# A change to a kernel

A Trainium2 kernel in raw Bass. Each change is traced through the code before it is run; then its result is given, and at the end why.

## The inputs

From the reference program:

~~~python
D_MODEL = 2048
BATCH = 1
SEQ = 256
DEPTH = 1
CHUNK = 64
MIX_WIDTH = D_MODEL
GLA_HEADS = 4
GLA_DV = MIX_WIDTH // 2 // GLA_HEADS
GLA_DK = GLA_DV // 2
GLA_GATE_RANK = 16
GLA_TAU = 16.0
RET_HEADS = 4
RET_DV = MIX_WIDTH // 2 // RET_HEADS
RET_DK = RET_DV
ROPE_BASE = 10000.0
PEER_HEADS = 8
PEER_NKEYS = 128
PEER_N = PEER_NKEYS * PEER_NKEYS
PEER_QDIM = 256
PEER_TOPK = 16
PEER_TOKEN_BLOCK = 128
LN_EPS = 1e-5
DEEPNORM_ALPHA = (2 * DEPTH) ** 0.25
DEEPNORM_BETA = (8 * DEPTH) ** -0.25
PROJ_SIZES = (GLA_HEADS * GLA_DK, GLA_HEADS * GLA_DK, GLA_HEADS * GLA_DV, GLA_HEADS * GLA_DV, GLA_GATE_RANK,
              RET_HEADS * RET_DK, RET_HEADS * RET_DK, RET_HEADS * RET_DV, RET_HEADS * RET_DV)
PROJ_COLS = sum(PROJ_SIZES)
VALUE_SLOTS = (2, 7)
kernel_name = "hybrid_gla_retention_peer_block"
_drawn_inputs = setup_inputs
def setup_inputs(seed: int = 0) -> dict:
    key = jax.random.key(seed)
    ks = jax.random.split(key, 16)
    f32 = jnp.float32
    def nrm(k, shape, scale):
        return jax.random.normal(k, shape, f32) * scale
    col_scale = jnp.concatenate([jnp.full((n,), DEEPNORM_BETA if i in VALUE_SLOTS else 1.0, f32)
                                 for i, n in enumerate(PROJ_SIZES)])
    return {
        "x": nrm(ks[0], (BATCH, SEQ, D_MODEL), 1.0),
        "w_in": nrm(ks[1], (DEPTH, D_MODEL, PROJ_COLS), D_MODEL ** -0.5) * col_scale,
        "w_gla_gate_up": nrm(ks[2], (DEPTH, GLA_GATE_RANK, GLA_HEADS * GLA_DK), GLA_GATE_RANK ** -0.5),
        "b_gla_gate": nrm(ks[3], (DEPTH, GLA_HEADS * GLA_DK), 0.1),
        "gla_norm_g": 1.0 + nrm(ks[4], (DEPTH, GLA_HEADS * GLA_DV), 0.02),
        "ret_norm_g": 1.0 + nrm(ks[5], (DEPTH, RET_HEADS * RET_DV), 0.02),
        "w_out": nrm(ks[6], (DEPTH, MIX_WIDTH, D_MODEL), MIX_WIDTH ** -0.5 * DEEPNORM_BETA),
        "ln1_g": 1.0 + nrm(ks[7], (DEPTH, D_MODEL), 0.02),
        "ln1_b": nrm(ks[8], (DEPTH, D_MODEL), 0.02),
        "w_peer_q": nrm(ks[9], (DEPTH, D_MODEL, PEER_HEADS * PEER_QDIM), D_MODEL ** -0.5),
        "peer_subkeys": nrm(ks[10], (DEPTH, PEER_HEADS, 2, PEER_NKEYS, PEER_QDIM // 2), (PEER_QDIM // 2) ** -0.5),
        "peer_u": nrm(ks[11], (DEPTH, PEER_N, D_MODEL), D_MODEL ** -0.5),
        "peer_v": nrm(ks[12], (DEPTH, PEER_N, D_MODEL), DEEPNORM_BETA),
        "ln2_g": 1.0 + nrm(ks[13], (DEPTH, D_MODEL), 0.02),
        "ln2_b": nrm(ks[14], (DEPTH, D_MODEL), 0.02),
    }
def setup_inputs(seed=0):
    import zlib
    import numpy as np
    out = dict(_drawn_inputs(seed))
    spreads = {}
    factors = {'gla_norm_g': 3.24, 'ret_norm_g': 3.302, 'ln2_g': 2.781, 'ln2_b': 2.788}
    for name, (base, spread) in spreads.items():
        noise = np.random.default_rng([zlib.crc32(name.encode()), seed]).standard_normal(out[name].shape)
        drawn = base * np.exp(spread * noise) if base else spread * noise
        out[name] = jnp.asarray(drawn.astype(out[name].dtype))
    for name, factor in factors.items():
        out[name] = (out[name] * factor).astype(out[name].dtype)
    return out
~~~

## The kernel

This version passes the check below. Parts that the changes do not touch are left out, as marked.

~~~python
import numpy as np
from contextlib import ExitStack
import concourse.bass as bass
from concourse import mybir
F32 = mybir.dt.float32
F32R = mybir.dt.float32r
U32 = mybir.dt.uint32
ALU = mybir.AluOpType
ACT = mybir.ActivationFunctionType
AX = mybir.AxisListType
P = 128
T, D = 256, 2048
TT, KT = T // P, D // P
# ... lines 14 to 16 left out
RH, RDK, RDV = 4, 256, 256
# ... lines 18 to 29 left out
A_END, V_END, B_END, O_END, Q_END = 6, 10, 14, 18, 22
STEPS = 8
VRING = 8
LEAD = 3
# ... lines 34 to 38 left out
def constants():
# ... lines 40 to 51 left out
    scale = np.float32(RDK ** -0.5)
# ... lines 53 to 57 left out
def build(nc, x, w_in, w_up, b_gate, gla_g, ret_g, w_out, ln1_g, ln1_b, w_q, subkeys, peer_u, peer_v,
          ln2_g, ln2_b, keep_c, mix_c, out):
    ctx = ExitStack()
    with ctx:
        sem = lambda name: ctx.enter_context(nc.semaphore(name))
        base = -(-nc.sbuf_base // 64) * 64
        K = 1024
        def at(name, off, shape, dt=F32):
            return nc.alloc_sbuf_tensor_at(name, shape, dt, offset=base + off)
        BIG, HT, WRK, CST = 0, 128 * K, 160 * K, 200 * K
        act_w = at("act_w", BIG, [P, 2, T // 4, P // 2, 4])
        xT = at("xT", HT, [P, 2, KT, T], F32R)
        xT_hi, xT_lo = xT[:, 0], xT[:, 1]
        raw = at("raw", BIG, [P, RING, 2 * COL])
        w_lo = at("w_lo", BIG, [P, RING, 2 * COL], F32R)
        w_hi = at("w_hi", BIG + 32 * K, [P, HI_RING, 2 * COL], F32R)
        proj_v = at("proj_v", BIG + 64 * K, [P, TT, 4 * COL])
        proj_n = at("proj_n", BIG + 96 * K, [P, 24, T])
        mixc = at("mixc", WRK, [P, sum(MIX.values())])
        x_sb = at("x_sb", WRK + 13 * K, [P, TT, D])
        o_sb = at("o_sb", WRK + 13 * K, [P, TT, D])
        gains = at("gains", BIG + 96 * K, [P, D])
        glr_raw = at("glr_raw", BIG + 80 * K, [P, KT, P])
        glr_hi = at("glr_hi", BIG + 64 * K, [P, KT, P], F32R)
        glr_lo = at("glr_lo", BIG + 72 * K, [P, KT, P], F32R)
        wup = at("wup", WRK + 37 * K, [P, GH * GDK])
        small = at("small", CST + 6656, [P, 200])
        keepc = at("keepc", CST + 1536, [P, sum(KEEP.values())])
        b_cum, lvl_e, k_out, a_gla = (at(n, BIG + (48 + 4 * i) * K, [P, 4, T]) for i, n in enumerate(("b_cum", "lvl_e", "k_out", "a_gla")))
        lvl_q, lvl_k = at("lvl_q", BIG + 120 * K, [P, 4, T]), at("lvl_k", BIG + 124 * K, [P, 4, T])
        q_in = at("q_in", WRK + 29 * K, [P, 4, T])
        a_far = at("a_far", WRK + 33 * K, [P, GH, P])
        q_far = at("q_far", WRK + 35 * K, [P, GH, 4, CH])
        a_ret = at("a_ret", BIG + 48 * K, [P, RH, 3, P])
# ... lines 92 to 101 stand in the diff
        scores = at("scores", BIG + 80 * K, [P, TT, 2 * PH, NK])
        cand = at("cand", BIG + 96 * K, [P, TT * PH, TOPK * TOPK])
        vals = at("vals", BIG + 112 * K, [P, TT, 2 * PH, TOPK])
        idx_u = at("idx_u", BIG + 114 * K, [P, TT, 2 * PH, TOPK], U32)
        idx_f = at("idx_f", BIG + 116 * K, [P, TT, PH, 2, TOPK])
        tops = at("tops", BIG + 118 * K, [P, TT * PH, TOPK])
        sel_u = at("sel_u", BIG + 119 * K, [P, TT * PH, TOPK], U32)
        sel_ab = at("sel_ab", BIG + 120 * K, [P, 2, TT * PH, TOPK], U32)
        sel_f = at("sel_f", BIG + 122 * K, [P, 2, TT * PH, TOPK])
        ijg = at("ijg", BIG + 124 * K, [P, 3, TT, P])
        u_raw = [at(f"u_raw{s}", off, [P, 4 * COL]) for s, off in enumerate((WRK, WRK + 8 * K, BIG + 64 * K))]
# ... lines 113 to 115 left out
        hot_j = at("hot_j", CST, [P, 4, P])
        hot_i = at("hot_i", CST + 2560, [P, 4, P])
        pick_ig = at("pick_ig", CST + 4608, [P, 2, T])
        cross_sb = [at("cross_early", CST + 2560, [P, T]), at("cross_late", CST + 6656, [P, T])]
        HALF = D // 2
        v_raw = at("v_raw", WRK, [P, VRING, HALF])
        v_lo = at("v_lo", WRK, [P, VRING, HALF], F32R)
        v_hi = at("v_hi", HT, [P, 4, HALF], F32R)
        m_hi = at("m_hi", CST + 2560, [P, 2, T], F32R)
        m_lo = at("m_lo", CST, [P, 2, T], F32R)
        v_hi4 = at("v_hi4", BIG + 32 * K, [P, 8, HALF], F32R)
        m_hi4, m_lo4 = at("m_hi4", BIG + 8 * K, [P, 4, T], F32R), at("m_lo4", BIG + 12 * K, [P, 4, T], F32R)
# ... lines 128 to 134 stand in the diff
                if k == name:
                    return tensor[:, off:off + n]
                off += n
        ident = cols(keepc, KEEP, "ident")
        iota = cols(keepc, KEEP, "iota")
        mc = lambda name: cols(mixc, MIX, name)
        bias4 = small[:, 0:4]
        stat6 = small[:, 8:8 + 96].rearrange("p (n s) -> p n s", s=6)
        mv = small[:, 104:136].rearrange("p (n s) -> p n s", s=2)
        rstd = small[:, 136:152]
# ... lines 145 to 149 left out
        glrT = at("glrT", CST + 4608, [P, T])
        ps = ctx.enter_context(nc.psum_tensor("ps", [P, 8, 512], F32))
        def bank(i, n=1):
            return ps[:, i:i + n, :].rearrange("p a b -> p (a b)")
        lvl_x = bank(6, 2)
        iota_ps = bank(6)[:, 0:P]
        pick = bank(2, 2).rearrange("p (n a) -> p n a", a=TOPK)
        def tile_w(half, il):
            return act_w[:, half, :, bass.ds(il, 1), :].rearrange("p q o t -> p q (o t)")
        def by_four(row):
            return row.rearrange("p (q t) -> p q t", t=4)
        def u_bank(i):
            return bank((0, 1, 7)[i % 3])
        def slot(j, f):
            return (4 * j + f) % UR
        keep_in, mix_in, glrw_in, wup_in = sem("keep_in"), sem("mix_in"), sem("glrw_in"), sem("wup_in")
        x_in = [sem(f"x_in{i}") for i in range(4)]
        x_half, raw_half, hi_half, lo_half = sem("x_half"), sem("raw_half"), sem("hi_half"), sem("lo_half")
        raw_in = [sem(f"raw_in{i}") for i in range(RING)]
        step_free, hi_done, lo_done, acc_free = sem("step_free"), sem("hi_done"), sem("lo_done"), sem("acc_free")
        tr_done, tr_hi, tr_lo = sem("tr_done"), sem("tr_hi"), sem("tr_lo")
        glrw_hi, glrw_lo, glr_done, glrT_done, logit_done = (sem(n) for n in ("glrw_hi", "glrw_lo", "glr_done", "glrT_done", "logit_done"))
        logsig_act, b_done, decay_act, decay_d, decay_done = (sem(n) for n in ("logsig_act", "b_done", "decay_act", "decay_d", "decay_done"))
        lvl_diff, lvl_exp, lvl_ready, lvl_mm, lvl_acc = (sem(n) for n in ("lvl_diff", "lvl_exp", "lvl_ready", "lvl_mm", "lvl_acc"))
# ... lines 174 to 181 stand in the diff
        ut_done, uhi_done, ulo_done, uparts_free, gelu_done, gelu_free = (
            sem(n) for n in ("ut_done", "uhi_done", "ulo_done", "uparts_free", "gelu_done", "gelu_free"))
        cross_done, u_sum = sem("cross_done"), sem("u_sum")
        iota_done, ones_done, hot_done, spread_mm, spread_free = sem("iota_done"), sem("ones_done"), sem("hot_done"), sem("spread_mm"), sem("spread_free")
        v_in = [sem(f"v_in{i}") for i in range(4)]
        v_hi_done, m_hi_done, v_lo_done, v_free, sum_done = sem("v_hi_done"), sem("m_hi_done"), sem("v_lo_done"), sem("v_free"), sem("sum_done")
        last_in, y_done, out_done = sem("last_in"), sem("y_done"), sem("out_done")
        ln_stat, ln_rstd = sem("ln_stat"), sem("ln_rstd")
        win = w_in[0]
        w_rows = lambda w, k: w[2 * k * P:2 * (k + 1) * P, :].rearrange("(k p) n -> p k n", p=P)
        wq_rows = w_q[0].rearrange("(q f l) n -> q l f n", q=4, f=KT)
        u_rows = peer_u[0].rearrange("(i b l) (q d) -> i q l b d", b=4, l=32, q=4)
        v_rows = peer_v[0].rearrange("(i j) d -> i j d", j=P)
        def raw_count(g):
            return 16 * (g + 1) if not isinstance(g, int) or g < O_END else 16 * O_END + 64 * (g + 1 - O_END)
        def used(g, k=STEPS - 1):
            return RING + STEPS * g + k + 1
# ... lines 199 to 202 left out
        def _(sp):
            def load_step(g, k, w, col):
                sp.wait_ge(step_free, STEPS * g + k + 1)
# ... lines 206 to 222 left out
            with nc.allow_non_contiguous_dma(reason="512 bias values, one channel a partition"):
                sp.dma_start(bias4, b_gate[0].rearrange("(h p) -> p h", p=P)).then_inc(wup_in, 16)
            load(1, win, GQ + COL)
            sp.dma_start(mixc[:], mix_c).then_inc(mix_in, 16)
            with sp.Fori(2, A_END) as g:
                load(g, win, RQ + (g - 2) * COL)
            for g in range(A_END, B_END):
                half, first = divmod(g - A_END, 4)
                load(g, win, (GV if first < 2 else RV) + 2 * COL * half + COL * (first % 2))
# ... lines 232 to 239 stand in the diff
                    sp.dma_start(gains[:, D // 2:], ret_g[0:1, :].to_broadcast([P, D // 2])).then_inc(gains_in, 16)
            with sp.Fori(B_END, O_END) as g:
                load(g, w_out[0], (g - B_END) * COL)
            sp.wait_ge(acc_free, freed(B_END + 1))
            sp.dma_start(sk_raw[:], subkeys[0].rearrange("h s k d -> k (h s) d")).then_inc(sk_in, 16)
            for g in range(O_END, Q_END):
                col = (g - O_END) * COL
                for k in range(STEPS):
                    sp.wait_ge(step_free, STEPS * g + k + 1)
                    for q in range(4):
# ... lines 250 to 259 stand in the diff
                    sp.dma_start(u_raw[s][32 * q:32 * q + 32, :].rearrange("p (b d) -> p b d", b=4),
                                 u_rows[bass.ds(i, 1), q].rearrange("i l b d -> l (i b) d")).then_inc(u_in[s], 16)
            load_u(0, 0)
            load_u(1, 1)
            for i in range(2, 9):
                if i == 8:
# ... lines 266 to 269 left out
            with sp.Fori(3, U_TWO // 3) as ii:
# ... lines 271 to 273 left out
            with sp.Fori(U_TWO // 2, P // 2) as ii:
# ... lines 275 to 277 left out
            sp.sem_inc(v_free, VRING)
            def load_v(i, s):
                sp.dma_start(v_raw[:, 2 * s:2 * s + 2, :].rearrange("p a b -> p (a b)"), v_rows[bass.ds(i, 1)].rearrange("i j d -> j (i d)")).then_inc(v_in[s], 16)
            for s in range(2):
                sp.wait_ge(ut_done, 4 * (P - 1) + 4 * s)
                load_v(s, s)
# ... lines 284 to 293 stand in the diff
            sp.dma_start(ln2b_sb[:], ln2_b[0:1, :].to_broadcast([P, D])).then_inc(last_in, 16)
            for a in range(TT):
                for b in range(4):
                    c = slice(b * COL, (b + 1) * COL)
                    sp.wait_ge(y_done, 4 * a + b + 1)
                    sp.dma_start(out[0, a * P:(a + 1) * P, c], h1_again[:, a, c]).then_inc(out_done, 16)
# ... lines 300 to 305 stand in the diff
            def hi_steps(g, ks):
                for k in ks:
                    act.wait_ge(raw_in[k], raw_count(g))
                    act.wait_ge(step_free, used(g, k - HI_RING))
                    act.activation(w_hi[:, k % HI_RING, :], raw[:, k, :], ACT.Copy).then_inc(hi_done, 1)
            def evac_n(g, dst, tile):
                act.wait_ge(step_free, used(g))
                act.activation(dst[:, tile:tile + 4, :], bank(2 * (g % 2), 2).rearrange("p (a b) -> p a b", a=4), ACT.Copy).then_inc(acc_free, 1)
            def evac_t(g):
                act.wait_ge(step_free, used(g))
                act.activation(proj_v[:, :, (g - A_END) * COL:(g - A_END + 1) * COL], ps[:, 2 * (g % 2):2 * (g % 2) + 2, :], ACT.Copy).then_inc(acc_free, 1)
# ... lines 317 to 321 left out
            def level_exp(l):
                act.wait_ge(lvl_diff, l + 1)
                act.activation(lvl_e[:], lvl_e[:], ACT.Abs)
                act.drain()
                if l == 0:
                    act.wait_ge(lvl_free, 1)
                act.activation(lvl_x, lvl_e[:].rearrange("p h t -> p (h t)"), ACT.Exp, scale=-1.0).then_inc(lvl_exp, 1)
# ... lines 329 to 336 left out
            act.activation(w_hi[:, 0, 0:COL], raw[:, 0, 0:COL], ACT.Copy).then_inc(hi_half, 1)
            act.wait_ge(raw_in[0], 16)
            act.activation(w_hi[:, 0, COL:2 * COL], raw[:, 0, COL:2 * COL], ACT.Copy).then_inc(hi_done, 1)
# ... lines 340 to 345 left out
            act.activation(glr_hi[:], glr_raw[:], ACT.Copy).then_inc(glrw_hi, 1)
# ... lines 347 to 350 left out
            act.activation(glrT[0:RANK, :], bank(4)[0:RANK, 0:T], ACT.Copy).then_inc(glrT_done, 1)
# ... lines 352 to 356 left out
            act.drain()
            hi_steps(1, (7,))
            act.activation(lvl_q[:], lvl_e[:], ACT.Exp, scale=-1.0)
            act.drain()
            act.activation(lvl_k[:], lvl_q[:], ACT.Ln, bias=1.0).then_inc(logsig_act, 1)
# ... lines 362 to 370 left out
            for g in range(4, A_END + 1):
                hi_steps(g, (0,))
                level_exp(2 * g - 8)
                hi_steps(g, (1, 2, 3, 4))
                level_exp(2 * g - 7)
                hi_steps(g, (5, 6, 7))
            for g in range(A_END + 1, B_END):
                hi_steps(g, range(4))
                evac_t(g - 1) if g <= V_END else gate(g - 1)
                hi_steps(g, range(4, STEPS))
            for c in range(3):
                act_turn(act, 1, c)
                hi_steps(B_END, (c,))
            act_turn(act, 1, 3)
            gate(B_END - 1)
            for c in range(4, 8):
                hi_steps(B_END, (c - 1,))
                act_turn(act, 1, c)
            hi_steps(B_END, (7,))
            for g in range(B_END + 1, O_END):
                hi_steps(g, range(STEPS))
            hi_steps(O_END, range(4))
# ... lines 393 to 419 stand in the diff
                hi_steps(g, (0,))
                if g > O_END + 1:
                    evac_scores(g - O_END - 2)
                hi_steps(g, (1, 2, 3))
                evac_n(g - 1, qT, 4 * (g - 1 - O_END))
                hi_steps(g, range(4, STEPS))
            evac_scores(2)
            def u_high(ii, j, fs):
                for f in fs:
                    act.wait_ge(ut_done, ii * 24 + 4 * j + f + 1)
                    act.activation(u_hi[:, slot(j, f), :], u_t[:, slot(j, f), :], ACT.Copy).then_inc(uhi_done, 1)
            def cross(ii, j, late):
                act.wait_ge(uparts_free, ii * 24 + 4 * j + UR + 4)
                act.activation(cross_sb[late][:], u_bank(j)[:, T:2 * T], ACT.Copy).then_inc(cross_done, 1)
            def gelu(ii, j, far):
                act.wait_ge(u_sum, ii * 6 + j + 1)
                z = u_bank(j)[:, 0:T]
# ... lines 437 to 442 left out
            def ones(n):
                act.activation(act_w[:, 1, 4 * n:4 * n + 4].rearrange("p q (a i) t -> p (q a) (i t)", i=P // 4), iota.unsqueeze(1).to_broadcast([P, 8, P]),
                               ACT.Copy, bias=1.0, scale=0.0).then_inc(ones_done, 1)
# ... lines 446 to 453 left out
            act.activation(iota_ps, iota, ACT.Copy).then_inc(iota_done, 1)
# ... lines 455 to 462 left out
            for i in range(U_TURN // 6 * 6, U_SPREAD + 2):
                u_tile(i // 6, i % 6, 1)
                if i == U_TURN + 1:
                    act.wait_ge(ijg_mm, 1)
                    act.activation(pick_ig[:], ps[:, 4:6, 0:T], ACT.Copy).then_inc(ijg_sb, 1)
# ... lines 468 to 477 left out
            def v_first(s):
                act.wait_ge(v_in[s], 16)
                act.wait_ge(uparts_free, UR + 4 * (P - 1) + 2 * s + 1)
                act.activation(v_hi[:, 2 * s, :], v_raw[:, 2 * s, :], ACT.Copy).then_inc(v_hi_done, 1)
                act.wait_ge(spread_free, P - U_SPREAD)
                act.activation(by_four(m_hi[:, s, :]), tile_w(0, s), ACT.Copy).then_inc(m_hi_done, 1)
# ... lines 484 to 487 left out
                act.activation(v_hi[:, 2 * s + 1, :], v_raw[:, 2 * s + 1, :], ACT.Copy).then_inc(v_hi_done, 1)
            def v_high(ii, s, half, last=False):
                vh = [v_hi4[:, 2 * s + h, :] if last else v_hi[:, 2 * (s % 2) + h, :] for h in range(2)]
                act.wait_ge(v_in[s], ii * 16 + 16)
                if not last:
                    act.wait_ge(v_free, ii * 8 + 2 * s + 5)
                act.activation(vh[0], v_raw[:, 2 * s, :], ACT.Copy).then_inc(v_hi_done, 1)
                if not last:
                    act.wait_ge(v_free, ii * 8 + 2 * s + 6)
                act.activation(by_four(m_hi4[:, s, :] if last else m_hi[:, s % 2, :]),
                               tile_w(half, ii * 4 + s - P // 2 * half), ACT.Copy).then_inc(m_hi_done, 1)
                act.activation(vh[1], v_raw[:, 2 * s + 1, :], ACT.Copy).then_inc(v_hi_done, 1)
# ... lines 500 to 502 left out
                v_high(0, s, 0)
            with act.Fori(1, P // 8) as ii:
                for s in range(4):
                    v_high(ii, s, 0)
            act.wait_ge(gelu_free, P - U_SPREAD)
            with act.Fori(P // 8, P // 4 - 1) as ii:
                for s in range(4):
# ... lines 510 to 517 stand in the diff
        def norm_apply(dve, o, gain, shift, a, done):
# ... lines 519 to 524 stand in the diff
            dve.tensor_tensor(xT_lo[:, sl, :].rearrange("p a b -> p (a b)"), bank(4 + c % 4),
                              xT_hi[:, sl, :].rearrange("p a b -> p (a b)").bitcast(F32), ALU.subtract).then_inc(tr_lo, 1)
        @block.vector
        def _(dve):
            dve.memset(power[:], -0.5)
            for c in range(8):
                turn_lo(dve, 0, c)
            dve.wait_ge(glrw_hi, 1)
            dve.tensor_tensor(glr_lo[:], glr_raw[:], glr_hi[:].bitcast(F32), ALU.subtract).then_inc(glrw_lo, 1)
# ... lines 534 to 536 left out
            for h in range(GH):
                dve.tensor_scalar(k_out[:, h, :], bank(5, 2)[:, h * T:(h + 1) * T], bias4[:, h:h + 1], 0.0, ALU.add, ALU.min)
            dve.wait_ge(mix_in, 16)
            dve.drain()
            dve.tensor_tensor(k_out[:], k_out[:], lvl_k[:], ALU.subtract)
            dve.drain()
            for h in range(GH):
                dve.tensor_tensor_scan(b_cum[:, h, :], mc("scan"), k_out[:, h, :], 0.0, ALU.mult, ALU.add)
            dve.drain()
            dve.tensor_scalar(b_cum[:], b_cum[:], 1.0 / 16.0, None, ALU.mult).then_inc(b_done, 1)
            dve.drain()
            chunks = lambda t: t[:].rearrange("p h (c n) -> p (h c) n", n=CH)
            dve.tensor_tensor(chunks(lvl_q), chunks(b_cum)[:, :, CH - 1:CH].to_broadcast([P, GH * NCH, CH]), chunks(b_cum), ALU.subtract).then_inc(decay_d, 1)
# ... lines 550 to 553 left out
            dve.drain()
# ... lines 555 to 557 left out
            dve.drain()
# ... lines 559 to 561 left out
            dve.drain()
            dve.tensor_tensor(q_far[:, :, 2:4, :].rearrange("p h c n -> p h (c n)"), q_far[:, :, 0:2, :].rearrange("p h c n -> p h (c n)"),
                              whole(1).to_broadcast([P, GH, 2 * CH]), ALU.mult).then_inc(decay_done, 1)
            dve.drain()
            masks = mc("masks").rearrange("p (l n) -> p l n", l=LEVELS + 1)
            def gather(n):
# ... lines 568 to 570 left out
                if n == 0:
                    dve.tensor_tensor(a8, s, masks[:, LEVELS:LEVELS + 1, :].to_broadcast([P, 8, P]), ALU.mult).then_inc(lvl_free, 1)
                    dve.drain()
                    dve.tensor_copy(a8[0:CH, :, CH:P], bank(4)[0:CH, :].rearrange("p (a b) -> p a b", a=8))
                    dve.tensor_copy(a_far[:].rearrange("p h n -> p (h n)"), bank(5)).then_inc(far_sb, 1)
                else:
                    dve.drain()
                    dve.copy_predicated(a8, masks[:, n - 1:n, :].bitcast(U32).to_broadcast([P, 8, P]), s).then_inc(lvl_acc, 1)
            cos2, sin2 = (mc(n).unsqueeze(1).to_broadcast([P, 2, T]) for n in ("cos", "sin"))
            def rotate(g):
# ... lines 581 to 586 left out
                dve.drain()
                dve.tensor_tensor(t1, t1, cos2, ALU.mult)
                dve.tensor_tensor(t2, t2, cos2, ALU.mult)
                dve.drain()
                dve.tensor_tensor(dst[:, :, 0, :], t1, rot_tmp[:, :, 0, :], ALU.subtract)
                dve.tensor_tensor(dst[:, :, 1, :], t2, rot_tmp[:, :, 1, :], ALU.add).then_inc(rot_done, 1)
            x4 = lvl_x.rearrange("p (h t) -> p h t", h=GH)
            for l in range(LEVELS):
# ... lines 595 to 599 left out
                dve.tensor_tensor(blocks(lvl_e), bb, bb[:, :, m - 1:m].to_broadcast([P, GH * T // (2 * m), 2 * m]), ALU.subtract).then_inc(lvl_diff, 1)
# ... lines 601 to 605 left out
                dve.tensor_tensor(lvl_k[:], gk, x4, ALU.mult).then_inc(lvl_ready, 1)
# ... lines 607 to 614 left out
            def head_moments(first):
                dve.drain()
# ... lines 617 to 620 left out
                dve.drain()
            dve.wait_ge(gains_in, 32)
            for h in range(GH):
# ... lines 624 to 626 left out
                dve.tensor_tensor(o_sb[:, :, c], both_heads(h), gains[:, c].unsqueeze(1).to_broadcast([P, TT, GDV]), ALU.mult).then_inc(o_norm, 1)
# ... lines 628 to 630 left out
            dve.drain()
            dve.scalar_tensor_tensor(v4, v4, EPS, mva[:, :, 0:4, 1], ALU.add, ALU.add).then_inc(stat_done, 1)
            decay = mc("decay").rearrange("p (h a n) -> p h (a n)", h=RH, a=3)
            for h in (0, 2):
                dve.wait_ge(rs_mm, h // 2 + 1)
                dve.tensor_tensor(a_ret[:, h:h + 2].rearrange("p h a n -> p h (a n)"), bank(4 + h, 2)[:, 0:6 * P].rearrange("p (h n) -> p h n", h=2),
                                  decay[:, h:h + 2, :], ALU.mult).then_inc(ra_done, 1)
            def ret_norm():
# ... lines 639 to 642 left out
                dve.tensor_scalar(pairs(var16)[:, :, 4:8], mva[:, :, 4:8, 1], EPS, None, ALU.add).then_inc(stat_done, 1)
                for h in range(RH):
                    c = slice(K + h * RDV, K + (h + 1) * RDV)
                    for a in range(TT):
                        n = a * 8 + 4 + h
                        ins = dve.scalar_tensor_tensor(o_sb[:, a, c], both_heads(h)[:, a, :], mv[:, n, 0:1], gains[:, c], ALU.subtract, ALU.mult)
                    ins.then_inc(ro_norm, 1)
            def mix_block(n):
# ... lines 651 to 653 left out
                dve.tensor_tensor(z, z, sig[:], ALU.mult)
                dve.wait_ge(rstd_done, 1 + n // 2)
                dve.drain()
                for h in (2 * n, 2 * n + 1):
                    c = slice(h * GDV, (h + 1) * GDV)
                    for a in range(TT):
                        r = rstd[:, a * 8 + h:a * 8 + h + 1]
                        ins = dve.scalar_tensor_tensor(o_sb[:, a, c], o_sb[:, a, c], r, z[:, a, (h % 2) * GDV:(h % 2 + 1) * GDV], ALU.mult, ALU.mult)
                ins.then_inc(acc_free, 1)
            ret_norm()
            for n in range(3):
                mix_block(n)
            for c in range(4):
                turn_lo(dve, 1, c)
            mix_block(3)
# ... lines 669 to 675 stand in the diff
                dve.scalar_tensor_tensor(y_sb[:, :, c], x_again[:, :, c], float(ALPHA),
                                         ps[:, 2 * (g % 2):2 * (g % 2) + 2, :], ALU.mult, ALU.add).then_inc(acc_free, 1)
                dve.drain()
                stat_block(dve, y_sb, g - B_END)
            def y_last(a):
                g, c = O_END - 1, slice(3 * COL, 4 * COL)
                ins = dve.scalar_tensor_tensor(y_sb[:, a, c], x_again[:, a, c], float(ALPHA), ps[:, 2 * (g % 2) + a, :], ALU.mult, ALU.add)
                if a:
                    ins.then_inc(acc_free, 1)
                dve.drain()
                dve.bn_stats(stat6[:, 4 * a + 3, :], y_sb[:, a, c])
                dve.drain()
# ... lines 688 to 723 stand in the diff
                s = j % 3 if three else j % 2
                if f == 0:
                    if three:
                        before = 2 * (ii - 1) + j // 3 + 3 * (s < 2)
                    elif isinstance(ii, int) and ii == 0:
                        before = j // 2
# ... lines 730 to 735 left out
            def route_best(stage, part):
                a, rows = part // 4, range(4 * (part % 4), 4 * (part % 4) + 4)
                sums = range(2 * part, 2 * part + 2)
                dve.drain()
                if stage == 0:
                    dve.wait_ge(score_sb, part % 4 + 1)
# ... lines 742 to 750 left out
                elif stage == 3:
# ... lines 752 to 754 left out
                    dve.drain()
# ... lines 756 to 773 left out
            def route_split():
                dve.drain()
# ... lines 776 to 779 left out
                dve.drain()
                dve.tensor_tensor(tops[:], tops[:], gmax[:].unsqueeze(2).to_broadcast([P, TT * PH, TOPK]), ALU.subtract).then_inc(soft_d, 1)
                dve.tensor_copy(sel_f[:], sel_ab[:])
            def route_pick(s, a, stage, part):
                h0 = 4 * part
                p4 = pick.rearrange("p (h k) a -> p h k a", h=4)
                dve.drain()
# ... lines 787 to 793 left out
                else:
                    dve.tensor_reduce(ijg[:, s, a, h0 * TOPK:(h0 + 4) * TOPK], pick, AX.X, ALU.add).then_inc(ijg_done, 1)
            def route_gates():
                dve.wait_ge(soft_e, 1)
                dve.drain()
                dve.tensor_reduce(gmax[:], tops[:], AX.X, ALU.add)
                dve.drain()
                dve.reciprocal(rstd[:], gmax[:])
                dve.drain()
                dve.tensor_tensor(ijg[:, 2].rearrange("p a (h k) -> p (a h) k", k=TOPK), tops[:],
                                  rstd[:].unsqueeze(2).to_broadcast([P, TT * PH, TOPK]), ALU.mult).then_inc(ijg_done, 1)
# ... lines 805 to 808 left out
            def u_add(ii, j, late=0):
                dve.wait_ge(cross_done, ii * 6 + j + 1)
                z = u_bank(j)[:, 0:T]
                dve.tensor_tensor(z, z, cross_sb[late][:], ALU.add).then_inc(u_sum, 1)
# ... lines 813 to 849 left out
            def spread(q, r):
                dve.drain()
                dve.wait_ge(spread_mm, q + 1)
                g4 = act_w[:, :, bass.ds(q, 1)].rearrange("p h q i t -> p h (q i) t")
                dve.tensor_tensor(g4, g4, bank(2 + r).rearrange("p (t h i) -> p h i t", t=4, h=2), ALU.mult).then_inc(spread_free, 1)
            def weigh(ii, j):
                i = ii * 6 + j
                dve.drain()
                dve.wait_ge(gelu_done, i + 1)
                w = tile_w(1, i - P // 2)
                dve.tensor_tensor(w, w, by_four(u_bank(j)[:, 0:T]), ALU.mult).then_inc(gelu_free, 1)
# ... lines 861 to 889 left out
            def v_low(ii, s, half, last=False):
# ... lines 891 to 893 left out
                dve.tensor_tensor(v_lo[:, 2 * s, :], v_raw[:, 2 * s, :], vh[0].bitcast(F32), ALU.subtract)
                dve.wait_ge(m_hi_done, ii * 4 + s + 1)
                dve.tensor_tensor(by_four(ml), tile_w(half, ii * 4 + s - P // 2 * half), by_four(mh.bitcast(F32)), ALU.subtract).then_inc(v_lo_done, 1)
                dve.wait_ge(v_hi_done, ii * 8 + 2 * s + 2)
                dve.tensor_tensor(v_lo[:, 2 * s + 1, :], v_raw[:, 2 * s + 1, :], vh[1].bitcast(F32), ALU.subtract).then_inc(v_lo_done, 1)
# ... lines 899 to 903 left out
            with dve.Fori(1, P // 8) as ii:
                for s in range(4):
                    v_low(ii, s, 0)
            with dve.Fori(P // 8, P // 4 - 1) as ii:
                for s in range(4):
# ... lines 909 to 915 stand in the diff
            def last_stat(a, b):
                dve.bn_stats(stat6[:, 4 * a + b, :], h1_again[:, a, b * COL:(b + 1) * COL])
            def last_moments(a):
                dve.drain()
                dve.bn_aggr(mv[:, a, :], stat6[:, 4 * a:4 * a + 4, :])
                dve.drain()
                dve.tensor_scalar(var16[:, a:a + 1], mv[:, a:a + 1, 1], EPS, None, ALU.add).then_inc(ln_stat, 1)
            def last_apply(a, b):
                c = slice(b * COL, (b + 1) * COL)
                norm_apply(dve, h1_again[:, a, c], ln2g_sb[:, c], ln2b_sb[:, c], a, y_done)
            def late_bank(b):
                dve.wait_ge(sum_done, 2 + b)
                last_sum(1, b)
                dve.drain()
# ... lines 930 to 934 left out
            dve.drain()
# ... lines 936 to 952 left out
        def _(pool):
            def lo_steps(g, ks):
                for k in ks:
                    pool.wait_ge(hi_done, STEPS * g + k + 1)
                    pool.tensor_tensor(w_lo[:, k, :], raw[:, k, :], w_hi[:, k % HI_RING, :].bitcast(F32), ALU.subtract).then_inc(lo_done, 1)
            def ln_power(n, c):
                pool.wait_ge(ln_stat, n)
                pool.tensor_tensor(rstd[:, c], var16[:, c], power[:, c], ALU.pow).then_inc(ln_rstd, 1)
            def head_power(n):
                pool.wait_ge(stat_done, n + 1)
                half = lambda t: t.rearrange("p (a h) -> p a h", a=TT)[:, :, 4 * n:4 * n + 4]
                pool.tensor_tensor(half(rstd), half(var16), half(power), ALU.pow).then_inc(rstd_done, 1)
            pool.wait_ge(hi_half, 1)
            pool.tensor_tensor(w_lo[:, 0, 0:COL], raw[:, 0, 0:COL], w_hi[:, 0, 0:COL].bitcast(F32), ALU.subtract).then_inc(lo_half, 1)
            pool.wait_ge(hi_done, 1)
            pool.tensor_tensor(w_lo[:, 0, COL:2 * COL], raw[:, 0, COL:2 * COL], w_hi[:, 0, COL:2 * COL].bitcast(F32), ALU.subtract).then_inc(lo_done, 1)
            lo_steps(0, range(1, STEPS))
            with pool.Fori(1, V_END) as g:
                lo_steps(g, range(STEPS))
            lo_steps(V_END, range(2))
            head_power(0)
            lo_steps(V_END, range(2, STEPS))
            lo_steps(V_END + 1, range(STEPS))
            lo_steps(V_END + 2, range(2))
            head_power(1)
# ... lines 978 to 988 stand in the diff
                r = n % UR
                pool.wait_ge(uhi_done, ii * 24 + n + 1)
                pool.tensor_tensor(u_lo[:, r, :], u_t[:, r, :], u_hi[:, r, :].bitcast(F32), ALU.subtract).then_inc(ulo_done, 1)
            with pool.Fori(0, P // 6) as ii:
                for n in range(24):
# ... lines 994 to 999 stand in the diff
        def _(pe):
            by_tile = lambda s, a, k: s[:, a, k * P:(k + 1) * P]
            def turn(src, use, c, ready, n):
                q = use * 8 + c
                pe.wait_ge(ready, n)
                if c >= 4:
                    pe.wait_ge(tr_lo, q - 3)
                for k in range(2):
                    for a in range(TT):
                        o = (k * TT + a) * P
                        ins = pe.transpose(bank(4 + c % 4)[:, o:o + P], by_tile(src, a, 2 * c + k), ident)
                ins.then_inc(tr_done, 1)
# ... lines 1012 to 1020 left out
            def steps_n(g, ks=range(STEPS)):
                for k in ks:
# ... lines 1023 to 1026 left out
                    else:
                        pe.wait_ge(lo_done, STEPS * g + k + 1)
# ... lines 1029 to 1037 left out
            def steps_t(g, ks=range(STEPS)):
                for k in ks:
                    if k == 0:
                        acc_wait(g)
                    pe.wait_ge(lo_done, STEPS * g + k + 1)
# ... lines 1043 to 1049 left out
            def turned_group(g, steps, src, use, ready, lead=LEAD):
                for c in range(lead):
                    turn(src, use, c, *ready(c))
                for k in range(STEPS):
                    pe.wait_ge(tr_lo, 8 * use + k + 1)
                    steps(g, (k,))
                    if k + lead < 8:
                        turn(src, use, k + lead, *ready(k + lead))
# ... lines 1058 to 1158 left out
            for g in range(B_END + 1, O_END - 1):
                steps_t(g)
            g = O_END - 1
            steps_t(g, range(STEPS - 2))
            pe.wait_ge(lo_done, STEPS * g + STEPS)
            for a in range(TT):
                for k in (STEPS - 2, STEPS - 1):
                    for kt in (2 * k, 2 * k + 1):
                        c, t = slice(kt % 2 * COL, (kt % 2 + 1) * COL), slice(a * P, (a + 1) * P)
                        ins = three(ps[:, 2 * (g % 2) + a, :], xT_hi[:, kt, t], xT_lo[:, kt, t], w_hi[:, k % HI_RING, c], w_lo[:, k, c], False, kt == KT - 1)
                    if a:
                        ins.then_inc(step_free, 1)
                if a == 0:
                    ins.then_inc(y_half, 1)
            pe.wait_ge(sk_in, 16)
            for c in range(4):
                if c == 1:
                    pe.wait_ge(ln_stat, TT)
                for k in range(4):
# ... lines 1178 to 1184 stand in the diff
                    pe.wait_ge(score_sb, n - 1)
                for a in range(TT):
                    for k in range(4):
                        r = 4 * n + k
                        ins = pe.matmul(bank(4 + 2 * (n % 2) + a)[:, k * NK:(k + 1) * NK], qT[:, r, a * P:(a + 1) * P], skT[:, r, :], start=True, stop=True)
                ins.then_inc(score_mm, 1)
            pe.sem_inc(uparts_free, UR)
            for g in range(O_END + 1, Q_END):
                steps_n(g, range(4))
                if g == O_END + 1:
                    pe.wait_ge(tr_lo, 24)
                query_scores(g - O_END - 1)
                steps_n(g, range(4, STEPS))
            def spread(q, r, first):
# ... lines 1199 to 1201 left out
                for k in range(4):
                    ins = pe.matmul(bank(2 + r)[:, k * P:(k + 1) * P], hot_j[:, k, :], hot_i[:, k, :], start=True, stop=True)
                ins.then_inc(spread_mm, 1)
            def u_tile(ii, j, begun=True, spreads=False, first=False, weighed=True):
# ... lines 1206 to 1211 left out
                for f in range(4):
# ... lines 1213 to 1216 left out
                    for k in range(4):
                        c = slice(k * P, (k + 1) * P)
                        kt = 4 * f + k
# ... lines 1220 to 1257 left out
            def v_begin():
                pe.wait_ge(gelu_free, P - U_SPREAD - 2)
                for a in (1, 0):
                    if a == 0:
                        pe.wait_ge(gelu_free, P - U_SPREAD)
                    for h in range(2):
# ... lines 1264 to 1266 left out
                        if a == 0:
                            ins.then_inc(v_free, 1)
            def v_tile(i, s):
                for h in range(2):
# ... lines 1271 to 1273 left out
                    ins.then_inc(v_free, 1)
# ... lines 1275 to 1306 left out
~~~

## The check

Each version is built for the chip and then run in the instruction-level simulator with its race detector on. The run must end, and the outputs must be finite and agree with the reference within bounds. A version can fail by a data race, a semaphore race, a deadlock, NaN or inf, wrong values, a read of memory that it has not written, or a refusal by the build. The simulator fills memory that was never written with NaN and refuses most reads of bytes that still belong to an earlier tile.

## Change 1, to the kernel above

~~~diff
--- before.py
+++ after.py
@@ -92,10 +92,11 @@
         rot_tmp = at("rot_tmp", BIG + 80 * K, [P, 2, 2, T])
         sig = at("sig", BIG + 56 * K, [P, TT, COL])
         y_sb = o_sb
-        ln_g = at("ln_g", BIG + 64 * K, [P, D])
-        ln_b = at("ln_b", BIG + 72 * K, [P, D])
+        ln_rows = at("ln_rows", CST + 5632, [P, 2, KT])
+        n_again = at("n_again", BIG + 32 * K, [P, TT, D])
+        ln1g_sb, ln1b_sb = at("ln1g_sb", BIG + 48 * K, [P, D]), at("ln1b_sb", BIG + 56 * K, [P, D])
         x_again = at("x_again", BIG + 112 * K, [P, TT, D])
-        h1_perm = at("h1_perm", BIG + 80 * K, [P, TT, D])
+        n_perm = at("n_perm", BIG + 80 * K, [P, TT, D])
         qT = at("qT", BIG + 64 * K, [P, 2 * PH, T])
         sk_raw = at("sk_raw", BIG + 96 * K, [P, 2 * PH, P])
         skT = at("skT", BIG + 104 * K, [P, 2 * PH, P])
@@ -128,7 +129,7 @@
         h1_again = at("h1_again", HT + 16 * K, [P, TT, D])
         ln2g_sb = at("ln2g_sb", WRK + 32 * K, [P, D])
         ln2b_sb = at("ln2b_sb", BIG, [P, D])
-        h1_dram = nc.dram_tensor("h1_dram", [T, D], F32, kind="Internal").ap()
+        n_dram = nc.dram_tensor("n_dram", [T, D], F32, kind="Internal").ap()
         def cols(tensor, table, name):
             off = 0
             for k, n in table.items():
@@ -174,8 +175,8 @@
         far_sb, lvl_free, o_mm, o_norm = sem("far_sb"), sem("lvl_free"), sem("o_mm"), sem("o_norm")
         rot_done, rs_mm, ra_done, ro_mm, ro_norm = (sem(n) for n in ("rot_done", "rs_mm", "ra_done", "ro_mm", "ro_norm"))
         sig_done, stat_done, rstd_done, gains_in = (sem(n) for n in ("sig_done", "stat_done", "rstd_done", "gains_in"))
-        x2_in, ln1_in, y_half, h1_done, h1_back, h1_out = (sem(n) for n in ("x2_in", "ln1_in", "y_half", "h1_done", "h1_back", "h1_out"))
-        h1p_done = sem("h1p_done")
+        x2_in, ln1_in, y_half, n_out, n_in, h1_ready = (sem(n) for n in ("x2_in", "ln1_in", "y_half", "n_out", "n_in", "h1_ready"))
+        n_block = sem("n_block")
         sk_in, sk_mm, sk_sb, score_mm, score_sb = (sem(n) for n in ("sk_in", "sk_mm", "sk_sb", "score_mm", "score_sb"))
         soft_d, soft_e, ijg_done, ijg_mm, ijg_sb = (sem(n) for n in ("soft_d", "soft_e", "ijg_done", "ijg_mm", "ijg_sb"))
         u_in = [sem(f"u_in{s}") for s in range(3)]
@@ -232,8 +233,10 @@
                 if g == V_END + 1:
                     sp.wait_ge(ro_mm, RH)
                     sp.dma_start(x_again[:], x[0].rearrange("(a p) d -> p a d", p=P)).then_inc(x2_in, 16)
-                    sp.dma_start(ln_g[:], ln1_g[0:1, :].to_broadcast([P, D])).then_inc(ln1_in, 16)
-                    sp.dma_start(ln_b[:], ln1_b[0:1, :].to_broadcast([P, D])).then_inc(ln1_in, 16)
+                    with nc.allow_non_contiguous_dma(reason="2 x 2048 values, one channel a partition"):
+                        for n, w in enumerate((ln1_g, ln1_b)):
+                            for q in range(4):
+                                sp.dma_start(ln_rows[32 * q:32 * q + 32, n, :], w[0].rearrange("(q f l) -> q l f", q=4, f=KT)[q]).then_inc(ln1_in, 16)
                 if g == A_END + 2:
                     sp.wait_ge(lvl_acc, LEVELS)
                     sp.dma_start(gains[:, 0:D // 2], gla_g[0:1, :].to_broadcast([P, D // 2])).then_inc(gains_in, 16)
@@ -250,10 +253,9 @@
                         sp.dma_start(raw[32 * q:32 * q + 32, k, :].rearrange("p (k n) -> p k n", k=2),
                                      wq_rows[q][:, 2 * k:2 * k + 2, col:col + COL]).then_inc(raw_in[k], 16)
                 if g == O_END + 1:
-                    sp.wait_ge(h1_done, 6)
-                    sp.wait_ge(h1_back, 2)
-                    sp.dma_start(h1_dram.rearrange("(a p) d -> p a d", p=P), y_sb[:]).then_inc(h1_out, 16)
-            sp.wait_ge(h1_out, 16)
+                    sp.wait_ge(n_block, 10)
+                    sp.dma_start(n_dram.rearrange("(a p) d -> p a d", p=P), n_perm[:]).then_inc(n_out, 16)
+            sp.wait_ge(n_out, 16)
             sp.wait_ge(tr_lo, 24)
             def load_u(i, s):
                 for q in range(4):
@@ -284,10 +286,16 @@
             sp.wait_ge(uparts_free, UR + 4 * P)
             for s in range(2, 4):
                 load_v(s, s)
-            sp.dma_start(h1_again[:], h1_dram.rearrange("(a p) d -> p a d", p=P)).then_inc(last_in, 16)
             sp.wait_ge(spread_mm, P - U_SPREAD)
             sp.dma_start(ln2g_sb[:], ln2_g[0:1, :].to_broadcast([P, D])).then_inc(last_in, 16)
-            with sp.Fori(1, P // 4) as ii:
+            with sp.Fori(1, P // 8 + 1) as ii:
+                for s in range(4):
+                    sp.wait_ge(v_free, ii * 8 + 2 * s + 2)
+                    load_v(ii * 4 + s, s)
+            sp.dma_start(n_again[:], n_dram.rearrange("(a p) d -> p a d", p=P)).then_inc(n_in, 16)
+            sp.dma_start(ln1g_sb[:], ln1_g[0:1, :].to_broadcast([P, D])).then_inc(n_in, 16)
+            sp.dma_start(ln1b_sb[:], ln1_b[0:1, :].to_broadcast([P, D])).then_inc(n_in, 16)
+            with sp.Fori(P // 8 + 1, P // 4) as ii:
                 for s in range(4):
                     sp.wait_ge(v_free, ii * 8 + 2 * s + 2)
                     load_v(ii * 4 + s, s)
@@ -300,6 +308,13 @@
             sp.wait_ge(out_done, 16 * TT * 4)
         def act_turn(act, use, c):
             act.wait_ge(tr_done, use * 8 + c + 1)
+            act.activation(xT_hi[:, 2 * c:2 * c + 2, :].rearrange("p a b -> p (a b)"), bank(4 + c % 4), ACT.Copy).then_inc(tr_hi, 1)
+        def act_scaled_turn(act, c):
+            act.wait_ge(tr_done, 16 + c + 1)
+            for k in range(2):
+                z, kt = bank(4 + c % 4)[:, k * T:(k + 1) * T], 2 * c + k
+                act.activation(z, z, ACT.Identity, bias=ln_rows[:, 1, kt:kt + 1], scale=ln_rows[:, 0, kt:kt + 1])
+            act.drain()
             act.activation(xT_hi[:, 2 * c:2 * c + 2, :].rearrange("p a b -> p (a b)"), bank(4 + c % 4), ACT.Copy).then_inc(tr_hi, 1)
         @block.scalar
         def _(act):
@@ -393,27 +408,15 @@
             for c in range(4):
                 act.wait_ge(sk_mm, c + 1)
                 act.activation(skT[:, 4 * c:4 * c + 4, :].rearrange("p a b -> p (a b)"), bank(4 + c), ACT.Copy).then_inc(sk_sb, 1)
-            part = lambda y, b: y.rearrange("p (q f l) -> p q f l", f=KT, q=4)[:, :, 4 * b:4 * b + 4, :]
-            part_perm = lambda h, b: h.rearrange("p (f q l) -> p q f l", f=KT, q=4)[:, :, 4 * b:4 * b + 4, :]
-            def h1_order(b):
-                for a in range(TT):
-                    act.wait_ge(h1_done, 2 * b + a - 1)
-                    act.activation(part_perm(h1_perm[:, a, :], b), part(y_sb[:, a, :], b), ACT.Copy).then_inc(h1p_done, 1)
-            act_turn(act, 2, 0)
-            act_turn(act, 2, 1)
-            h1_order(1)
-            act_turn(act, 2, 2)
-            h1_order(2)
-            hi_steps(O_END, (4,))
-            act_turn(act, 2, 3)
-            h1_order(3)
-            for k in range(5, STEPS):
-                act_turn(act, 2, k - 1)
+            act.wait_ge(ln1_in, 128)
+            for c in range(4):
+                act_scaled_turn(act, c)
+            for k in range(4, STEPS):
                 hi_steps(O_END, (k,))
-            act_turn(act, 2, 7)
-            for a in range(TT):
-                act.activation(part(y_sb[:, a, :], 0), part_perm(h1_perm[:, a, :], 0), ACT.Copy).then_inc(h1_back, 1)
+                act_scaled_turn(act, k)
             def evac_scores(n):
+                if n == 0:
+                    act.wait_ge(n_out, 16)
                 act.wait_ge(score_mm, n + 1)
                 act.activation(scores[:, :, 4 * n:4 * n + 4, :].rearrange("p a r k -> p a (r k)"), ps[:, 4 + 2 * (n % 2):6 + 2 * (n % 2), :], ACT.Copy).then_inc(score_sb, 1)
             for g in range(O_END + 1, Q_END):
@@ -510,8 +513,6 @@
                     v_high(ii, s, 1)
             for s in range(4):
                 v_high(P // 4 - 1, s, 1, last=True)
-        def cols_of(y, b):
-            return y.rearrange("p (q b m) -> p q b m", q=4, b=4)[:, :, b, :]
         def stat_block(dve, y, c):
             for a in range(TT):
                 dve.bn_stats(stat6[:, 4 * a + c, :], y[:, a, c * COL:(c + 1) * COL])
@@ -519,6 +520,8 @@
             dve.scalar_tensor_tensor(o, o, mv[:, a, 0:1], gain, ALU.subtract, ALU.mult)
             dve.drain()
             dve.scalar_tensor_tensor(o, o, rstd[:, a:a + 1], shift, ALU.mult, ALU.add).then_inc(done, 1)
+        def part(row, f0, n):
+            return row.rearrange("p (q f l) -> p q f l", q=4, f=KT)[:, :, f0:f0 + n, :]
         def turn_lo(dve, use, c):
             dve.wait_ge(tr_hi, use * 8 + c + 1)
             sl = slice(2 * c, 2 * c + 2)
@@ -669,7 +672,6 @@
             for c in range(4, 8):
                 turn_lo(dve, 1, c)
             dve.wait_ge(x2_in, 16)
-            dve.wait_ge(ln1_in, 32)
             for g in range(B_END, O_END - 1):
                 c = slice((g - B_END) * COL, (g - B_END + 1) * COL)
                 dve.wait_ge(step_free, used(g))
@@ -688,36 +690,28 @@
                 dve.bn_aggr(mv[:, a, :], stat6[:, 4 * a:4 * a + 4, :])
                 dve.drain()
                 dve.tensor_scalar(var16[:, a:a + 1], mv[:, a:a + 1, 1], EPS, None, ALU.add).then_inc(ln_stat, 1)
-            two = lambda row, c: row.rearrange("p (q f l) -> p q f l", q=4, f=KT)[:, :, 2 * c:2 * c + 2, :]
-            def ln1_first(c, a):
-                o = two(y_sb[:, a, :], c)
-                dve.scalar_tensor_tensor(o, o, mv[:, a, 0:1], two(ln_g[:], c), ALU.subtract, ALU.mult)
+            in_perm = lambda row, f0, n: row.rearrange("p (f q l) -> p q f l", f=KT, q=4)[:, :, f0:f0 + n, :]
+            def ln1_block(f0, n, a):
                 dve.wait_ge(ln_rstd, 1 + a)
-                dve.drain()
-                for kt in (2 * c, 2 * c + 1):
-                    band = lambda row: row.rearrange("p (q f l) -> p q f l", q=4, f=KT)[:, :, kt, :]
-                    ins = dve.scalar_tensor_tensor(h1_perm[:, a, kt * P:(kt + 1) * P].rearrange("p (q l) -> p q l", q=4), band(y_sb[:, a, :]),
-                                                   rstd[:, a:a + 1], band(ln_b[:]), ALU.mult, ALU.add)
-                ins.then_inc(h1p_done, 1)
-            def ln1_block(b, a):
-                norm_apply(dve, cols_of(y_sb[:, a, :], b), cols_of(ln_g[:], b), cols_of(ln_b[:], b), a, h1_done)
+                dve.tensor_scalar(in_perm(n_perm[:, a, :], f0, n), part(y_sb[:, a, :], f0, n), mv[:, a, 0:1], rstd[:, a:a + 1],
+                                  ALU.subtract, ALU.mult).then_inc(n_block, 1)
             dve.wait_ge(y_half, 1)
             y_last(0)
             dve.wait_ge(step_free, used(O_END - 1))
             y_last(1)
             for c in range(2):
                 for a in range(TT):
-                    ln1_first(c, a)
+                    ln1_block(2 * c, 2, a)
+            for a in range(TT):
+                ln1_block(4, 4, a)
             turn_lo(dve, 2, 0)
-            ln1_block(1, 0)
             turn_lo(dve, 2, 1)
-            ln1_block(1, 1)
-            ln1_block(2, 0)
+            for a in range(TT):
+                ln1_block(8, 4, a)
             turn_lo(dve, 2, 2)
-            ln1_block(2, 1)
             turn_lo(dve, 2, 3)
             for a in range(TT):
-                ln1_block(3, a)
+                ln1_block(12, 4, a)
             for c in range(4, 8):
                 turn_lo(dve, 2, c)
             def u_quarter(ii, j, f, three=False):
@@ -909,7 +903,8 @@
                     v_low(ii, s, 1)
             for s in range(4):
                 v_low(P // 4 - 1, s, 1, last=True)
-            dve.wait_ge(last_in, 48)
+            dve.wait_ge(h1_ready, 8)
+            dve.wait_ge(last_in, 32)
             def last_sum(a, b):
                 c = slice(b * COL, (b + 1) * COL)
                 dve.scalar_tensor_tensor(h1_again[:, a, c], h1_again[:, a, c], float(ALPHA), bank(4 * a + b), ALU.mult, ALU.add)
@@ -978,11 +973,10 @@
             lo_steps(V_END + 2, range(2, STEPS))
             with pool.Fori(B_END - 1, O_END) as g:
                 lo_steps(g, range(STEPS))
-            lo_steps(O_END, range(3))
+            lo_steps(O_END, range(2))
             for a in range(TT):
                 ln_power(1 + a, slice(a, a + 1))
-            pool.wait_ge(h1p_done, 4)
-            lo_steps(O_END, range(3, STEPS))
+            lo_steps(O_END, range(2, STEPS))
             with pool.Fori(O_END + 1, Q_END) as g:
                 lo_steps(g, range(STEPS))
             def u_low(ii, n):
@@ -994,6 +988,14 @@
                     u_low(ii, n)
             for n in range(8):
                 u_low(P // 6, n)
+            pool.wait_ge(n_in, 48)
+            for a in range(TT):
+                for b in range(4):
+                    o, n_in_order = part(h1_again[:, a, :], 4 * b, 4), n_again[:, a, :].rearrange("p (f q l) -> p q f l", f=KT, q=4)[:, :, 4 * b:4 * b + 4, :]
+                    pool.wait_ge(v_free, VRING + 2 * (P // 2 + 6 + 4 * a + b))
+                    pool.tensor_tensor(o, n_in_order, part(ln1g_sb[:], 4 * b, 4), ALU.mult)
+                    pool.drain()
+                    pool.tensor_tensor(o, o, part(ln1b_sb[:], 4 * b, 4), ALU.add).then_inc(h1_ready, 1)
             for a in range(TT):
                 ln_power(1 + TT + a, slice(a, a + 1))
         @block.tensor
@@ -1178,7 +1180,7 @@
                     ins = pe.transpose(bank(4 + c)[:, k * P:(k + 1) * P], sk_raw[:, 4 * c + k, :], ident)
                 ins.then_inc(sk_mm, 1)
             pe.wait_ge(sk_sb, 4)
-            turned_group(O_END, steps_n, h1_perm, 2, lambda c: (h1p_done, 2 * c + 2 if c < 2 else 2 * (c // 2) + 4), lead=2)
+            turned_group(O_END, steps_n, n_perm, 2, lambda c: (n_block, 2 * c + 2 if c < 2 else 2 * (c // 2) + 4), lead=4)
             def query_scores(n):
                 pe.wait_ge(acc_free, freed(O_END + n + 2))
                 if n >= 2:
~~~

### Trace

1. The hunks, in diff order.
 - Tensors: `ln_rows` at CST+5632; `n_again` at BIG+32K; `ln1g_sb` and `ln1b_sb` at BIG+48K and BIG+56K; `n_perm` replaces `h1_perm` at BIG+80K; `ln_g` and `ln_b` go.
 - `n_dram` replaces `h1_dram`. Semaphores `n_out`, `n_in`, `h1_ready`, `n_block` replace four old ones.
 - SP: eight small DMAs fill `ln_rows`; `n_perm` is stored after `n_block` 10; the V load loop is split at ii=17, with three loads on `n_in` between.
 - ACT: `act_scaled_turn` applies gain and bias in PSUM banks 4 to 7; `h1_order` and the copy back go; `evac_scores(0)` waits for `n_out`.
 - DVE: `ln1_block` writes normalised values in permuted order; the tail waits for `h1_ready` 8 and `last_in` 32.
 - Pool: `ln_power` comes one step earlier; the `h1p_done` wait goes; a new loop builds `h1_again`.
 - PE: `turned_group` takes `n_perm`, with lead 4.

2. Is `ln_rows` placed safely? It takes 2 x 16 x 4 = 128 bytes, CST+5632 to 5760. `glrT` ends at 4608+1024 = 5632, and `small` starts at 6656. `pick_ig` covers 4608 to 6656, but ACT writes it only in the U phase, after ACT's own reads of `ln_rows`. Lines 145 to 149 are left out. Eight DMAs give 128, and `act.wait_ge(ln1_in, 128)` asks for the full total, so no partial count can satisfy it.

3. Is the gain indexed correctly? Partition 32q+l, column f holds w[512q+32f+l]. `in_perm` puts that feature at 128f+32q+l of `n_perm`, so transpose kt=f places it on partition 32q+l. `ln_rows[:, 0, kt:kt+1]` is its gain. The values agree.

4. Does the scaled turn order itself? It waits `tr_done` 16+c+1, rewrites both 256-column halves in place, and has `act.drain()` before the copy to `xT_hi`. DVE reads the bank after `tr_hi`; PE reuses it after `tr_lo` q-3, which for c=4 is 17, the end of `turn_lo(2, 0)`. ScalarE may read and write fp32 PSUM, and scale and bias may be [128,1] pointers. The bank hand-over holds.

5. Does the new lead deadlock? `n_block` counts are 2, 4, 6, 8, 10 after features 0-1, 2-3, 4-7, 8-11, 12-15. PE asks 2, 4, 6, 6, 8, 8, 10, 10 for c=0 to 7, which matches the features read. Turns 0 to 3 need only 6, reached before any `turn_lo(2, ...)`. Turn 4 follows step 0 and needs 8; DVE reaches 8 after `turn_lo` 0 and 1. Turn 6 needs 10, after `turn_lo` 3. ACT's high part for step 4 comes after turns 0 to 3, and turn 4 was issued after step 0. Pool runs low steps 0 and 1, then both powers, whose `ln_stat` does not depend on group O_END. No cycle is visible.

6. Can scores overwrite `n_perm` during its store? Both lie at BIG+80K to 96K. ACT waits `n_out` 16 before `evac_scores(0)`, and `score_mm` follows PE's transposes. SP issues the store before loading group O_END+2, and ACT reaches that wait only in that group. `u_raw[1]` at WRK+8K to 16K overlaps `y_sb`, which starts at WRK+13K; SP loads it after `n_out`, which implies `n_block` 10, so DVE's reads have ended.

7. May the three late loads overwrite `act_w`? Half 0 of `act_w` is 64 x 64 x 4 x 4 = 64K, BIG to BIG+64K. The split loop starts with ii=1 and waits for `v_free` 10 at s=0; a middle trip, ii=8, s=0, waits for 66; its last trip, ii=16, s=3, waits for 128+6+2 = 136 = 8+2x64. Tiles 0 to 63 are therefore finished, and their half 0 weights were consumed. The second loop resumes at tile 68 with `ii * 4 + s`, so no V tile is lost. The start of these DMAs is ordered. SP waited for `n_out` before them, so `n_dram` is complete.

8. Is Pool's construction of `h1_again` itself sound? It waits for `n_in` 48, all three loads, then for `v_free` 8+2x70 = 148 at a=0, b=0; 156 at a=1, b=0; 162 at a=1, b=3. All are reachable, as 124 tiles give 256. Each operand is [P,4,4,32] in SBUF, and a `pool.drain()` separates multiply from add. `h1_again`, HT+16K to 32K, clears `v_hi`, HT to HT+16K. Eight increments satisfy DVE's final wait. `last_in` has two loads left, 32.

9. Who else owns BIG+32K to 64K after the loads? `v_hi4 = at("v_hi4", BIG + 32 * K, [P, 8, HALF], F32R)`: 8 x 1024 x 4 = 32K, exactly BIG+32K to 64K. It therefore covers `n_again` (32K to 48K), `ln1g_sb` (48K to 56K) and `ln1b_sb` (56K to 64K) completely. ACT writes it in `v_high(P // 4 - 1, s, 1, last=True)`; `vh[0]` and `vh[1]` reach all eight slots for s=0 to 3.

10. Does something make ACT wait for Pool's reads? In `v_high` with last=True the only wait is `v_in[s]` at 31x16+16 = 512; the `v_free` waits are skipped. ACT's previous trip, ii=30, s=3, waited for `v_free` up to 240+6+6 = 252. That exceeds Pool's last threshold 162, but it shows only PE progress. Pool's wait is a start condition; no increment on its reads feeds PE, ACT or SP. The only increment after them is `h1_ready`, whose only wait, `dve.wait_ge(h1_ready, 8)`, stands after all of `v_low`, the last four included. Even `n_in` is waited for by Pool alone.

11. Could an indirect chain close it? SP's V loads wait for `v_free` only; `v_in` says that V data landed, nothing of Pool's reads. DVE's `v_low` follows `v_hi_done` and `m_hi_done` from ACT. Pool's next increment is `ln_rstd` at the tail, after DVE's last moments. The left-out lines are common to both versions and cannot name the new `h1_ready` or `n_in`. No chain exists. In likely time Pool ends many tiles earlier, so values may be right, but the order is not enforced.

12. Ranking: counts, indices and the scaled transposes close. The fault is ACT's last `v_hi4` writes against Pool's reads of `n_again`, `ln1g_sb` and `ln1b_sb`. The missing order is the same on every schedule, so the race detector should report it before any value comparison matters. The forecast is a data race; the residual chance is a detector that looks only at accesses close in time.

Verdict before the run: it fails with a data race (chance of passing: 22 in 100).

### Result

The version failed with a data race.

~~~text
RaceCondition: Single-core race (core 0)
WRITE(v_hi4_113) without proper synchronization with prior op READ(n_again_79) which is Pool instruction #699, but this WRITE is only synchronized with Pool instructions through #698.
Prior Instruction I-5659 :  PL TensorTensor wait:S[v_free]>=148 out=[dt.float32@h1_again_116_set:[[4096, 128], [512, 4], [1, 128]]] in=[dt.float32@n_again_79_set:[[4096, 128], [32, 4], [128, 4], [1, 32]], dt.float32@ln1g_sb_80_set:[[2048, 128], [512, 4], [1, 128]]] op=AluOpType.mult 
Current Instruction I-2672 : ACT Activation wait:S[v_in0]>=512 out=[dt.float32r@v_hi4_113_set:[[8192, 128], [1, 1024]]] in=[dt.float32@v_raw_108_set:[[8192, 128], [1, 1024]], 0, 1, 0] func=ActivationFunctionType.Copy  update:S[v_hi_done]++1
~~~

## Trying a fix

Step 10 names this fault. `WRITE(v_hi4_113)` is the last `v_high` at s=0, wait 512; `READ(n_again_79)` is Pool's first multiply, wait 148. The last copies need `h1_ready` 8, which covers the reads and the `n_in` loads; one ACT wait suffices.

~~~diff
--- before.py
+++ after.py
@@ -512,4 +512,5 @@
                 for s in range(4):
                     v_high(ii, s, 1)
+            act.wait_ge(h1_ready, 8)
             for s in range(4):
                 v_high(P // 4 - 1, s, 1, last=True)
~~~

All eight `h1_ready` increments follow Pool's reads of the gain, shift and `n_again`, and Pool has waited for `n_in` 48, so every `v_hi4` write is ordered. No deadlock is visible: Pool needs `v_free` at most 162, while ACT has already waited for 252 and the loads need 136. The remaining risk is a value error or second race in the tail that the first report hid. Chance of passing: 88 in 100.

The patched version passed the check.

The run confirms that one wait on `h1_ready` is enough for the simulator's race and value checks; the patched version was not run on a chip. The patch cures the fault. ACT's last copies give up their freedom to overlap Pool's construction of `h1_again`. "All eight `h1_ready` increments follow" holds for the set only: each follows its own block's reads, and the eighth follows all. No second fault appeared.

## Why change 1 failed

The rule comes from the Trainium skill's architecture page: engines run in parallel and are ordered only through semaphores. Before the change nothing was loaded into BIG+32K to 64K late in the V phase, and ACT's earlier `v_free` waits covered the last use of half 0 of `act_w` there.

On a chip. The same edge is missing. Between Pool's last threshold and ACT's last `v_free` wait lie 45 tiles, and 52 for the first read, so Pool would have to lag about that much for wrong data; whether it ever does is not run.

The trace in hindsight. The forecast was right, by the reported cause. Step 9 found the exact overlap and step 10 decided the case.

Step 10 has a false phrase: "The only increment after them is `h1_ready`". Two `ln_rstd` increments follow from `ln_power`, as step 11 says; they come after DVE's wait, so nothing changes. Step 11's "SP's V loads wait for `v_free` only" is false for tiles 0 to 3, whose loads follow waits for `ut_done` and `uparts_free`; SP issues those before the three `n_in` loads, so its conclusion stands for Pool's reads.

The message settles step 12's doubt about a detector that looks only at accesses close in time. The patched version, which differs by one wait, supports the closures in steps 2 to 8. The `n_in` DMA writes are covered there by the same wait, since Pool waits for `n_in` 48 first. Step 2 left lines 145 to 149 open.

To carry over. When late temporaries are placed under a buffer that another engine fills at the end, look for an order by semaphores, direct or through other engines, from each read of the temporaries to the first later write of the same bytes. A high count on a third engine's semaphore does not show that the reader has finished, unless that engine waited for the reader before it made the count.
